# A change to a kernel

A Trainium2 kernel in raw Bass. Each change is traced through the code before it is run; then its result is given, and at the end why.

## The inputs

From the reference program:

~~~python
D_MODEL = 1024
BATCH = 1
SEQ = 256
DEPTH = 2
CTX_LEN = 256
GRID_W = 64
POOL_GROUPS = 4
POOL_WINDOWS = (2, 4, 8, 16)
POOL_GROUP_DIM = 64
POOL_WIDTH = POOL_GROUPS * POOL_GROUP_DIM
NA_HEADS = 4
NA_HEAD_DIM = 64
NA_WIDTH = NA_HEADS * NA_HEAD_DIM
NA_WIN_ROWS = 8
NA_WIN_COLS = 16
NA_QCOLS = 16
NA_KCOLS = NA_QCOLS + NA_WIN_COLS
SGU_GROUPS = 4
SGU_GROUP_DIM = 64
SGU_WIDTH = SGU_GROUPS * SGU_GROUP_DIM
SGU_CHUNK = 128
MLA_HEADS = 4
MLA_Q_RANK = 256
MLA_KV_RANK = 128
MLA_NOPE_DIM = 64
MLA_ROPE_DIM = 32
MLA_V_DIM = 64
MLA_WIDTH = MLA_HEADS * MLA_V_DIM
MLA_SCALE = (MLA_NOPE_DIM + MLA_ROPE_DIM) ** -0.5
ROPE_BASE = 10000.0
ATTN_Q_BLOCK = 128
MIX_WIDTH = POOL_WIDTH + NA_WIDTH + SGU_WIDTH + MLA_WIDTH
IN_A = POOL_WIDTH
IN_B = 3 * NA_WIDTH
IN_C = 2 * SGU_WIDTH
IN_D = MLA_Q_RANK + MLA_KV_RANK + MLA_ROPE_DIM
OFF_B = IN_A
OFF_C = OFF_B + IN_B
OFF_D = OFF_C + IN_C
IN_WIDTH = OFF_D + IN_D
N_EXPERTS = 16
N_EXPERT_GROUPS = 4
TOP_K = 2
D_EXPERT = 256
~~~

The reference program's inputs, by name, type and shape:

~~~text
x: float32 [1, 256, 1024]
c: float32 [1, 1024]
ctx: float32 [1, 256, 1024]
c_ctx: float32 [1024]
ada_w: float32 [2, 1024, 6144]
ada_b: float32 [2, 6144]
norm1_g: float32 [2, 1024]
norm2_g: float32 [2, 1024]
w_in: float32 [2, 1024, 1952]
w_out: float32 [2, 1024, 1024]
pool_w: float32 [2, 4, 64, 64]
pool_s: float32 [2, 256]
na_rpb: float32 [2, 4, 15, 31]
sgu_norm_g: float32 [2, 256]
sgu_w: float32 [2, 4, 128, 128]
sgu_b: float32 [2, 4, 128]
mla_q_norm_g: float32 [2, 256]
mla_w_uq: float32 [2, 256, 384]
mla_kv_norm_g: float32 [2, 128]
mla_w_ukv: float32 [2, 128, 512]
router_w: float32 [1024, 16]
router_b: float32 [16]
moe_w_gate: float32 [2, 16, 1024, 256]
moe_w_up: float32 [2, 16, 1024, 256]
moe_w_down: float32 [2, 16, 256, 1024]
final_g: float32 [1024]
~~~

## The kernel

This version passes the check below. Parts that the changes do not touch are left out, as marked.

~~~python
from contextlib import ExitStack
import numpy as np
import concourse.bass as bass
from concourse import mybir
F32 = mybir.dt.float32
F32R = mybir.dt.float32r
ALU = mybir.AluOpType
ACT = mybir.ActivationFunctionType
AX = mybir.AxisListType
P = 128
D = 1024
KC = D // P
S = 256
T = 2 * S
DEPTH = 2
GRID = 64
ROWS = S // GRID
IN_W = 1952
HEADS = 4
E = 16
FE = 256
SLOTS = P
# ... lines 23 to 32 left out
BW = 256
N_ADA, N_WIN, N_WOUT = 24, 8, 4
# ... lines 35 to 41 left out
C_ID, C_ONE, C_EPS, C_COS, C_SIN, C_FLIP, C_NEGM, C_INV, C_RANK = np.cumsum(
# ... lines 43 to 79 left out
        half, ch = g % 2, g // 2
# ... lines 81 to 85 left out
    for part in range(2 * P // ROPE):
        for half in range(2):
# ... lines 88 to 93 left out
def build(nc, a, out):
    with ExitStack() as ctx:
# ... lines 96 to 175 left out
        N = Region(area_at, area_size)
# ... lines 177 to 180 left out
        nh = N.sb("nh", [P, 2, T])
        I = Region(area_at + 4096, area_size - 4096)
# ... lines 183 to 222 left out
        h_tok = [nc.alloc_sbuf_tensor_at(f"h_tok{i}", [P, 4, D], F32R, offset=h_at + 4 * KC * T * i) for i in range(2)]
        h_full = nc.alloc_sbuf_tensor_at("h_full", [P, 4, D], F32, offset=h_at)
# ... lines 225 to 241 left out
        ident = const[:, C_ID:C_ID + P]
        ones = const[:, C_ONE:C_ONE + P]
        eps = const[:, C_EPS:C_EPS + 1]
        bank = [ctx.enter_context(nc.psum_tensor(f"bank{i}", [P, 512], F32)) for i in range(8)]
# ... lines 246 to 256 left out
        ada_mm, m_row, m_turn, s_mod = sem("ada_mm"), sem("m_row"), sem("m_turn"), sem("s_mod")
# ... lines 258 to 276 left out
        s_const2, s_sel, s_pos, s_more, q_tok, q_ta, q_td = (sem(n) for n in (
            "s_const2", "s_sel", "s_pos", "s_more", "q_tok", "q_ta", "q_td"))
# ... lines 279 to 309 left out
        def quad(q):
            return [(q // QUADS, 4 * (q % QUADS) + g) for g in range(4)]
        W_COLS = [6, 7, 5, 4, 0, 1, 2, 3]
# ... lines 313 to 320 stand in the diff
        ORDER = []
        for l in range(DEPTH):
            w_in_blocks = [(l, N_ADA + b) for b in range(N_WIN)]
            w_out_blocks = [(l, N_ADA + N_WIN + b) for b in range(N_WOUT)]
            order = quad(0) + quad(1) if l == 0 else []
            for n in range(N_WIN):
                order = order + [w_in_blocks[n]]
                if l == 1 and n == 1:
# ... lines 329 to 336 stand in the diff
            return 2 if l < DEPTH - 1 else 1
        def split_index(l, r):
            return blocks_before(l) + l * SPLIT_PER_LAYER + r - N_ADA
        def raw_index(l, r):
            for n in range(DEPTH):
                before = blocks_before(n) + n * N_MOE + sum(len(o) for o in ORDER[:n])
                if (l, r) in ORDER[n]:
                    return before + ORDER[n].index((l, r))
            assert r == N_ADA + N_WIN + N_WOUT
            return blocks_before(l) + l * N_MOE + sum(len(o) for o in ORDER[:l + 1])
# ... lines 347 to 362 left out
        def units_before(l):
            return sum(len(combine_units(n)) for n in range(l))
        X_BANK = [4, 5, 6, 7, 1, 2, 4, 5]
# ... lines 366 to 374 stand in the diff
        def strips(l, c):
            return [2 * s + c % 2 for s in range(2)] if streams(l) == 2 else [c % 4]
        JOBS = 16
        MIX_ORDER = [0, 1, 2, 3, 6, 4, 5, 7]
        MIX_BANK = {0: 0, 1: 1, 4: 7, 5: 2}
# ... lines 380 to 411 left out
            return m, s0, n0 // RAW
        def dealt(tokens, nt, k):
# ... lines 414 to 419 stand in the diff
            return nth(role, e // 2, e % 2)
        def rounds(eng, l, one_round, skip, finish=None, rest=None):
            first = []
            def read_first():
                eng.wait_ge(s_more, l + 1)
                first.append(eng.value_load(more[0:1, 0:1], min_val=0, max_val=1))
# ... lines 426 to 475 left out
        def _(sp):
# ... lines 477 to 484 left out
            def load_block(l, p):
# ... lines 486 to 492 left out
                if r < N_ADA + N_WIN:
                    src, c0 = w_in[bl], W_COLS[r - N_ADA] * BW
                    w = min(BW, IN_W - c0)
                else:
                    src, c0, w = w_out[bl], (r - N_ADA - N_WIN) * BW, BW
                sp.dma_start(raw_of(bl, r)[:, :, 0:w],
                             src[:, c0:c0 + w].rearrange("(k p) n -> p k n", p=P)).then_inc(loaded[n % RAW], 16)
            def small_loads(l):
# ... lines 501 to 509 left out
                for half in range(2):
                    src = bass.AP(pw.tensor, (l * 4 + half) * 4096, [[64, 64], [8192, 2], [1, 64]])
                    sp.dma_start(pool_bd[64 * half:64 * half + 64, :, 64 * half:64 * half + 64], src).then_inc(s_small, 16)
# ... lines 513 to 521 left out
                for half in range(2):
                    src = bass.AP(rp.tensor, (2 * l + half) * HEADS * 6 * P, [[1, GRID], [P, HEADS * 6], [1, GRID]])
                    sp.dma_start(na_bias[64 * half:64 * half + 64, :, :, :].rearrange("p h r c -> p (h r) c"), src).then_inc(s_small, 16)
# ... lines 525 to 528 left out
            for l in range(DEPTH):
# ... lines 530 to 536 left out
                def one_round(k, l=l):
                    m, s0, n0 = round_start(l, k)
                    def load(role, i, j):
# ... lines 540 to 545 left out
                        for part, landed in enumerate((loaded[q], loaded_b[q])):
                            dst = raw[q][:, 4 * part:4 * part + 4, :]
                            if role < 2:
                                src = (w_gate, w_up)[part][l][bass.ds(2 * i + j, 1)]
                                src = src[:, 512 * role:512 * role + 512, :].rearrange("a (p k) n -> p (a k) n", k=4)
                            else:
                                src = w_down[l][bass.ds(2 * i + j, 1)].rearrange("a (f p) n -> p (a f) n", p=P)[:, part, :]
                                dst = dst.rearrange("p k n -> p (k n)")
                            sp.dma_start(dst, src).then_inc(landed, 16)
# ... lines 555 to 562 left out
                    def store_tokens():
                        for half in range(2):
                            cs = slice(half * 512, (half + 1) * 512)
                            sp.wait_ge(q_ta, l * KC + 4 * (half + 1))
                            sp.dma_start(h_rows.rearrange("(t p) d -> p t d", p=P)[:, :, cs], h_full[:, :, cs]).then_inc(h_out, 16)
# ... lines 568 to 611 left out
        def _(pool):
# ... lines 613 to 652 left out
            for l in range(DEPTH):
# ... lines 654 to 690 left out
                pool.wait_ge(s_mod, QUADS * l + 5)
# ... lines 692 to 767 left out
        def _(act):
# ... lines 769 to 771 left out
            def split(l, r):
# ... lines 773 to 787 left out
                act.activation(w_hi[slot][:, :, 0:w], raw[n % RAW][:, :, 0:w], ACT.Copy).then_inc(split_hi, 1)
            def split_part(l, p):
# ... lines 790 to 798 left out
                ins = act.activation(w_hi[slot][:, ks, :], raw[n % RAW][:, ks, :], ACT.Copy)
                ins.then_inc(split_hi if ks.stop == KC else part_hi, 1)
            def norm(i, width, which, l):
                ns = width // S
                if i == 0:
# ... lines 804 to 806 left out
                    act.activation(fold_t[:, :, :].rearrange("p t n -> p (t n)"), bank[6][:, :], ACT.Copy).then_inc(n_fold, 1)
                    act.wait_ge(n_sum, 2)
                elif i % 2:
# ... lines 810 to 817 left out
                else:
# ... lines 819 to 827 left out
                    def fold(t):
                        act.wait_ge(n_suu, before + 2 * t + 2)
                        act.activation(fold_t[:, t, :], bank[2][:, t * P:(t + 1) * P], ACT.Copy).then_inc(n_fold, 1)
# ... lines 831 to 851 left out
                    split(l, N_ADA)
                if which == 1:
                    act.wait_ge(r_sc, l + 1)
# ... lines 855 to 862 stand in the diff
                        if k >= 2:
                            act.wait_ge(q_tok, l * KC + k - 1)
                        for s in range(ns):
                            act.activation(nh[:, k % 2, s * S:(s + 1) * S], nsq[:, k % 4, s * S:(s + 1) * S], ACT.Identity,
# ... lines 867 to 871 left out
                act.wait_ge(s_mod, QUADS * l + 2)
                for k in range(KC):
# ... lines 874 to 880 left out
                    for s in range(ns):
                        act.activation(nh[:, k % 2, s * S:(s + 1) * S], nx[:, k % 2, s * S:(s + 1) * S], ACT.Identity,
                                       bias=mod_of[l][:, s, k:k + 1], scale=amp[:, 0, s, k:k + 1]).then_inc(n_h[i], 1)
                    act.wait_ge(n_h[i], ns * (k + 1))
                    act.activation(h_hi[:, k, 0:width], nh[:, k % 2, 0:width], ACT.Copy).then_inc(n_hi, 1)
# ... lines 886 to 903 left out
            for l in range(DEPTH):
                ns = streams(l)
                nt, width = 2 * ns, ns * S
                if l == 0:
                    for k in range(1, KC, 2):
                        act.wait_ge(s_xt, k + 1)
                        act.activation(x_t[:, k, :], bank[X_BANK[k]][:, :], ACT.Copy).then_inc(s_xev, 1)
# ... lines 911 to 918 left out
                for n in range(N_WIN):
# ... lines 920 to 940 left out
                    if n == 2:
                        act.wait_ge(s_wt, l + 1)
                        act.activation(sgu_wt[:, :, :].rearrange("p g n -> p (g n)"), bank[5][:, :], ACT.Copy).then_inc(s_wte, 1)
# ... lines 944 to 960 left out
                    if n == 6:
                        act.wait_ge(s_up, l * 7 + 5)
                        act.activation(k_mla[0:NOPE, 0, :], bank[4][0:NOPE, :], ACT.Copy)
                        act.activation(k_mla[0:NOPE, 1, :], bank[4][NOPE:P, :], ACT.Copy).then_inc(s_ke, 1)
                    if n == 6:
# ... lines 966 to 968 left out
                        act.activation(bias_hi[:, :, :, :], na_bias[:, :, :, :], ACT.Copy).then_inc(s_bias, 1)
                    if n == 7:
                        act.activation(v_na[:, 0:2, :].rearrange("p t n -> p (t n)"), bank[2][:, :], ACT.Copy).then_inc(proj_ea, 1)
                        act.wait_ge(s_up, l * 7 + 6)
                        act.activation(k_mla[0:NOPE, 2, :], bank[4][0:NOPE, :], ACT.Copy)
                        act.activation(k_mla[0:NOPE, 3, :], bank[4][NOPE:P, :], ACT.Copy).then_inc(s_ke, 1)
                        act.wait_ge(s_up, l * 7 + 7)
                        act.activation(v_mla[:, 0:2, :].rearrange("p t n -> p (t n)"), bank[5][:, :], ACT.Copy)
                        act.activation(v_mla[:, 2:4, :].rearrange("p t n -> p (t n)"), bank[6][:, :], ACT.Copy).then_inc(s_ve, 1)
# ... lines 978 to 981 left out
                for i in range(n_jobs + 2):
# ... lines 983 to 996 left out
                    if i >= 2:
# ... lines 998 to 1002 left out
                        act.activation(prob_t[q % 2][:, 0, 0:nkt, :].rearrange("p k n -> p (k n)"), bank[4][:, 0:nkt * P],
                                       ACT.Copy).then_inc(t_pa, 1)
# ... lines 1005 to 1007 left out
                for c in MIX_ORDER:
                    if c in MIX_BANK:
                        act.wait_ge(m_ps, 4 * l + MIX_PLACE[c])
                        src = bank[MIX_BANK[c]][:, 0:width]
                    else:
                        act.wait_ge(t_o, mixed_by(l, c))
                        src = o_feat[:, c, 0:width]
                    scale = vec[:, V_PS + 2 * l + c:V_PS + 2 * l + c + 1] if c < 2 else 1.0
                    act.activation(h_hi[:, c, 0:width], src, ACT.Identity if c < 2 else ACT.Copy, scale=scale).then_inc(m_hi, 1)
                act.dma_start(const2[:, :], a["const2"]).then_inc(s_const2, 16)
                def split_expert(l, k, role, i, j, last=False):
# ... lines 1019 to 1029 left out
                    act.activation(w_hi[slot][:, :, :], raw[q][:, :, :], ACT.Copy).then_inc(split_hi, 1)
# ... lines 1031 to 1035 left out
                def one_round(k, at_end=None, l=l):
                    m, s0, n0 = round_start(l, k)
                    def rows_out(i, j):
# ... lines 1039 to 1042 left out
                        act.activation(y_sb[par][:, 512:1024], bank[7][:, :], ACT.Copy).then_inc(q_ya, 1)
                    def first_rows(half):
                        act.wait_ge(x_first_mm, half + 1)
                        act.activation(x_row[0][:, half * 512:(half + 1) * 512], bank[6 + half][:, :], ACT.Copy).then_inc(x_first, 1)
# ... lines 1047 to 1056 left out
                    def step(i, j, e):
                        if e is None or 2 <= e < E:
                            rows_out(i, j - 2)
                        if e is None or 1 <= e <= E:
# ... lines 1061 to 1064 left out
                            act.activation(ht_hi[(j - 1) % 2][:, :, :].rearrange("p f n -> p (f n)"), bank[5][:, 0:2 * SLOTS],
                                           ACT.Copy).then_inc(q_th, 1)
# ... lines 1067 to 1099 left out
                def dense_round(k, at_end=None, l=l):
                    m, s0, n0 = round_start(l, k)
                    for e in range(E + 1):
# ... lines 1103 to 1115 left out
                        if e == 1:
                            act.wait_ge(d_tp, k + 1)
                            act.activation(onehot_t[:, 0:2, :].rearrange("p g n -> p (g n)"), bank[6][:, :], ACT.Copy).then_inc(d_ta, 1)
                        if e >= 1:
# ... lines 1120 to 1122 left out
                            act.wait_ge(used, (order(2, e - 3) if e >= 3 else 0) + s0)
                            act.activation(ht_hi[(e - 1) % 2][:, :, :].rearrange("p f n -> p (f n)"), bank[5][:, 0:2 * SLOTS],
                                           ACT.Copy).then_inc(q_th, 1)
# ... lines 1126 to 1129 left out
                        if e < E:
                            act.wait_ge(used, order(1, e) + s0)
# ... lines 1132 to 1135 left out
                def dense_rows(g, k, l=l):
# ... lines 1137 to 1139 left out
                    for n in range(2):
                        if g == 3 and n == 0:
                            act.wait_ge(d_half, k + 1)
                        else:
                            act.wait_ge(used, order(2, 4 * g + 3) + s0)
                        act.activation(y_hi[:, n * 512:(n + 1) * 512], bank[6 + n][:, :], ACT.Copy).then_inc(d_yh, 1)
# ... lines 1146 to 1155 left out
        def _(pe):
# ... lines 1157 to 1172 left out
            def modulate_rows(q, dst, k):
                l, j = quad(q)[k // 2]
                if k % 2 == 0:
                    pe.wait_ge(*landed(raw_index(l, j)))
                for g in range(4):
                    ins = pe.matmul(dst[32 * g:32 * g + 32, 0:BW], c_pad[:, k, :], wide(raw_of(l, j))[:, k % 2, g * BW:(g + 1) * BW],
                                    start=(k == 0), stop=(k == KC - 1))
                if k == KC - 1:
                    ins.then_inc(ada_mm, 1)
# ... lines 1182 to 1184 left out
            def turn(q, dst):
                pe.wait_ge(m_row, q + 1)
                rows = rows_buffer(q)
                for c in range(2):
                    ins = pe.transpose(dst[:, BW + c * P:BW + (c + 1) * P], rows[:, q % 2, c * P:(c + 1) * P], ident)
                ins.then_inc(m_turn, 1)
# ... lines 1191 to 1254 left out
            def tile_row(t):
                pe.wait_ge(n_rstd, roots_before(2) + t + 1)
                pe.transpose(bank[7][:, t * P:(t + 1) * P], rstd[:, t:t + 1].to_broadcast([P, P]), ident).then_inc(n_bc, 1)
# ... lines 1258 to 1265 left out
            for l in range(DEPTH):
                ns = streams(l)
                nt, width = 2 * ns, ns * S
                if l == 0:
# ... lines 1270 to 1278 left out
                    pe.transpose(bank[0][:, 112:N_VEC], raw_vec[1][0:N_VEC - 112, :], ident[0:N_VEC - 112, 0:N_VEC - 112]).then_inc(s_xt, 1)
# ... lines 1280 to 1309 left out
                def after_block(n, l=l):
                    if n == 2:
# ... lines 1312 to 1316 left out
                        if l:
                            pe.wait_ge(s_mod, IN_GAP[1] + 1)
# ... lines 1319 to 1358 left out
                if l == 0:
                    pe.wait_ge(s_mod, 2)
                for n in range(N_WIN):
# ... lines 1362 to 1368 left out
                    b0 = 2 * (n % 2)
# ... lines 1370 to 1401 left out
                    if n in AFTER_BLOCK[l]:
                        q = AFTER_BLOCK[l][n]
                        if q > min(AFTER_BLOCK[l].values()):
                            pe.wait_ge(s_mod, q)
# ... lines 1406 to 1409 left out
                def scores(i, l=l):
# ... lines 1411 to 1420 left out
                    if kind == "na":
# ... lines 1422 to 1426 left out
                        for hd in range(2) if t < 2 else ():
                            s = 2 - 2 * t
                            for part in (bias_hi, bias_lo):
                                ins = pe.matmul(dst[hd][:, 0:S], flip[:, :], part[:, 2 * pair + hd, s:s + 4, :].rearrange("p r c -> p (r c)"),
                                                start=False, stop=(part is bias_lo), skip_group_check=True)
# ... lines 1432 to 1436 left out
                def turn_prob(q, l=l):
# ... lines 1438 to 1440 left out
                    for hd in range(2):
# ... lines 1442 to 1444 left out
                        for kt in range(4 if jobs[q][2] < 2 else 2):
                            ins = pe.transpose(bank[4 + hd][:, kt * P:(kt + 1) * P], prob[q % 3][:, hd, kt * P:(kt + 1) * P], ident)
# ... lines 1447 to 1461 left out
                def mix(c, l=l, nt=nt, width=width):
# ... lines 1463 to 1465 left out
                    else:
                        for t in range(nt):
                            ins = pe.transpose(dst[:, t * P:(t + 1) * P], sgu_v[:, t, (c % 2) * P:(c % 2 + 1) * P], ident)
# ... lines 1469 to 1472 left out
                for i in range(n_jobs + 3):
# ... lines 1474 to 1476 left out
                        turn_prob(i - 2)
                    if i >= 3:
# ... lines 1479 to 1492 stand in the diff
                        mix(4)
                    if i == n_jobs + 1:
# ... lines 1495 to 1504 stand in the diff
                                        start=(c < 4 // ns), stop=(c >= KC - 4 // ns))
                    return ins
                for b in range(N_WOUT):
# ... lines 1508 to 1510 left out
                    for c in range(2):
# ... lines 1512 to 1516 left out
                        if b == N_WOUT - 1 and c == 0:
# ... lines 1518 to 1522 left out
                            for t in range(nt):
                                pe.matmul(bank[0][:, t * E:(t + 1) * E], col[0:E, 56 + t // 2:57 + t // 2].to_broadcast([E, P]),
                                          ident[0:E, 0:E], start=True, stop=True)
# ... lines 1526 to 1561 left out
                                        skip_group_check=True)
                    ins.then_inc(s_pos, 1)
                for k in range(KC):
# ... lines 1565 to 1574 stand in the diff
                    if k < 4:
# ... lines 1576 to 1584 stand in the diff
                        pe.wait_ge(q_p, 1)
                        for t in range(nt):
                            ins = pe.matmul(bank[6 + half][:, :], onehot[:, t, 0:SLOTS].bitcast(F32), h_full[:, t, half * 512:(half + 1) * 512],
                                            start=(t == 0), stop=(t == nt - 1))
                        ins.then_inc(x_first_mm, 1)
                    def row_numbers(i, dst):
                        source = onehot_b if k == 0 and isinstance(i, int) and i == 1 else onehot
                        pe.wait_ge(q_p, i + (m * (E // 2) + 1))
                        for j in range(2):
                            for t in range(nt):
                                ins = pe.matmul(dst[:, 4 * j:4 * j + 4], source[:, t, j * SLOTS:(j + 1) * SLOTS],
# ... lines 1596 to 1598 left out
                    def tokens(i, j, half=None):
# ... lines 1600 to 1603 left out
                        for b in range(2) if half is None else (half,):
                            for c in range(4):
                                ins = pe.transpose(bank[2 * (j % 2) + b][:, c * SLOTS:(c + 1) * SLOTS],
                                                   x_row[j % 2][:, (4 * b + c) * P:(4 * b + c + 1) * P], ident)
# ... lines 1608 to 1622 left out
                    def step(i, j, e):
                        if e is None or e >= 2:
                            down(i, j - 2, e if e is None else e - 2)
                        if e is None or 1 <= e <= E:
# ... lines 1627 to 1630 left out
                            if e == 1 and k == 0:
                                pe.wait_ge(s_mod, IN_NORM[0] + 1)
                            for f in range(2):
                                ins = pe.transpose(bank[5][:, f * P:(f + 1) * P], hid_m[:, f * P:(f + 1) * P], ident)
                            ins.then_inc(q_t, 1)
                        if e is None or 0 < e < E - 1:
                            if j == 1 and (e is None or e < E - 4):
                                pe.wait_ge(i_row, i + (m * (E // 2) + 3))
                            tokens(i, j + 1)
                        if e is None or e < E:
                            for role in range(2):
# ... lines 1642 to 1651 left out
                                if role == 1 and e == 0:
                                    if k == 0:
                                        tokens(0, 0, 1)
                                    pe.wait_ge(i_row, m * (E // 2) + 2)
                                    tokens(i, j + 1)
# ... lines 1657 to 1659 left out
                                for c in range(4 * role, 4 * role + 4):
                                    sl = slice((j % 2) * SLOTS, (j % 2 + 1) * SLOTS)
# ... lines 1662 to 1666 left out
                    if k == 0:
                        pe.wait_ge(q_ta, KC)
                        first_rows(0)
                    row_numbers(0, bank[0])
                    if k == 0:
                        turn(IN_NORM[l], bank[NORM_BANK])
# ... lines 1673 to 1675 left out
                    tokens(0, 0, None if k else 0)
# ... lines 1677 to 1683 left out
                    pe.sem_inc(used, N_MOE * n)
                    for sem_ in (g_hi, g_lo, q_t):
                        pe.sem_inc(sem_, E * n)
# ... lines 1687 to 1692 stand in the diff
                            if part == 1 and i == 1:
# ... lines 1694 to 1703 stand in the diff
                            ins.then_inc((g_hi, g_lo)[part], 1)
                    pe.wait_ge(q_p, DENSE // 2 + k + 1)
                    if k:
                        pe.wait_ge(d_x, KC * k)
                    for e in range(E + 1):
                        if e == E - 1 and at_end:
# ... lines 1710 to 1715 stand in the diff
                                    ins = pe.transpose(bank[6 + g // 2][:, (g % 2) * S + t * P:(g % 2) * S + (t + 1) * P],
                                                       onehot_g[:, t, g * SLOTS:(g + 1) * SLOTS].bitcast(F32), ident)
                            ins.then_inc(d_tp, 1)
# ... lines 1719 to 1724 left out
                        if e >= 1:
# ... lines 1726 to 1731 left out
                            for f in range(2):
                                ins = pe.transpose(bank[5][:, f * P:(f + 1) * P], hid_m[:, f * P:(f + 1) * P], ident)
                            ins.then_inc(q_t, 1)
                        if e < E:
                            for role in range(2):
                                pe.wait_ge(split_lo, order(role, e) + s0)
# ... lines 1738 to 1742 left out
                                for c in range(4 * role, 4 * role + 4):
                                    i, sl = e // 8, slice((e // 4 % 2) * SLOTS, (e // 4 % 2 + 1) * SLOTS)
# ... lines 1745 to 1747 left out
                        if e == 0:
                            pe.wait_ge(s_ga, 1)
                            for g in range(4):
                                for t in range(nt):
                                    ins = pe.matmul(bank[5][:, 4 * g:4 * g + 4], onehot_g[:, t, g * SLOTS:(g + 1) * SLOTS].bitcast(F32),
                                                    gates[:, t, 4 * g:4 * g + 4], start=(t == 0), stop=(t == nt - 1))
                            ins.then_inc(d_gp, 1)
                def dense_down(e, k, l=l):
                    m, s0, n0 = round_start(l, k)
                    pe.wait_ge(split_lo, order(2, e) + s0)
# ... lines 1758 to 1761 left out
                    elif e % 4 == 0:
# ... lines 1763 to 1797 left out
        def _(dve):
# ... lines 1799 to 1803 left out
            def split(l, r):
# ... lines 1805 to 1808 left out
                dve.tensor_tensor(w_lo[slot][:, :, 0:w], raw[n % RAW][:, :, 0:w], w_hi[slot][:, :, 0:w].bitcast(F32),
                                  ALU.subtract).then_inc(split_lo, 1)
# ... lines 1811 to 1821 left out
            def take_rows(q, src):
                dve.wait_ge(ada_mm, q + 1)
                if q >= 2:
                    dve.wait_ge(m_turn, q - 1)
                rows = rows_buffer(q)
                dve.tensor_copy(rows[:, q % 2, :], src[:, 0:BW]).then_inc(m_row, 1)
            def take_modulation(q, src):
                dve.wait_ge(m_turn, q + 1)
                l, v = q // QUADS, q % QUADS
                m = v * KC
                for s in range(2):
                    ins = dve.tensor_tensor(mod_of[l][:, s, m:m + KC].rearrange("p (g c) -> p g c", c=2),
                                            src[:, BW:2 * BW].rearrange("p (c g r) -> p g c r", c=2, r=32)[:, :, :, s],
                                            vec[:, V_ADAB + 48 * l + m:V_ADAB + 48 * l + m + KC].rearrange("p (g c) -> p g c", c=2), ALU.add)
                if v in (1, 4):
                    then(ins)
                    gain = V_N1 if v == 1 else V_N2
                    for s in range(2):
                        ins = dve.scalar_tensor_tensor(amp[:, v // 4, s, :], mod_of[l][:, s, m:m + KC], 1.0,
                                                       vec[:, gain + KC * l:gain + KC * (l + 1)], ALU.add, ALU.mult)
                ins.then_inc(s_mod, 1)
                dve.wait_ge(s_mod, q + 1)
            def norm(i, width, before_modulation=None):
# ... lines 1845 to 1855 left out
                def low(k):
                    dve.wait_ge(n_hi, i // 2 * KC + k + 1)
                    dve.tensor_tensor(h_lo[:, k, 0:width], nh[:, k % 2, 0:width], h_hi[:, k, 0:width].bitcast(F32),
                                      ALU.subtract).then_inc(n_lo, 1)
# ... lines 1860 to 1910 left out
            for l in range(DEPTH):
# ... lines 1912 to 1943 left out
                for n in range(N_WIN):
# ... lines 1945 to 1954 left out
                    if n == 7:
                        dve.wait_ge(s_bias, 3 * l + 2)
                        dve.tensor_tensor(bias_lo[:, :, :, :], na_bias[:, :, :, :], bias_hi[:, :, :, :].bitcast(F32), ALU.subtract).then_inc(s_bias, 1)
# ... lines 1958 to 2015 left out
                    if n in AFTER_BLOCK[l]:
                        take_rows(AFTER_BLOCK[l][n], bank[7])
# ... lines 2018 to 2026 left out
                def low_mix(c):
                    n = MIX_ORDER.index(c)
                    dve.wait_ge(m_hi, l * KC + n + 1)
                    hi = h_hi[:, c, 0:width].bitcast(F32)
                    if c < 2:
                        v0 = V_PS + 2 * l + c
                        ins = dve.scalar_tensor_tensor(h_lo[:, c, 0:width], bank[MIX_BANK[c]][:, 0:width], vec[:, v0:v0 + 1], hi,
                                                       ALU.mult, ALU.subtract)
                    else:
                        src = bank[MIX_BANK[c]][:, 0:width] if c in MIX_BANK else o_feat[:, c, 0:width]
                        ins = dve.tensor_tensor(h_lo[:, c, 0:width], src, hi, ALU.subtract)
                    ins.then_inc(m_lo, 1)
# ... lines 2039 to 2047 stand in the diff
                        for hd in range(2):
                            dve.wait_ge(t_sc, 2 * (j0 + i) + hd + 1)
# ... lines 2050 to 2072 left out
                def add_gated(dc, src, gate, signal):
                    for s in range(ns):
                        sl = slice(s * S, (s + 1) * S)
                        ins = dve.scalar_tensor_tensor(x_t[:, dc, sl], src[:, sl], mod_of[l][:, s, gate * KC + dc:gate * KC + dc + 1], x_t[:, dc, sl],
                                                       ALU.mult, ALU.add)
                    ins.then_inc(signal, 1)
                def split_expert(l, k, role, i, j, last=False):
# ... lines 2080 to 2083 left out
                    dve.tensor_tensor(w_lo[slot][:, :, :], raw[q][:, :, :], w_hi[slot][:, :, :].bitcast(F32), ALU.subtract).then_inc(split_lo, 1)
                def one_hot(pair):
                    for j in range(2):
                        e = 2 * pair + j
                        ins = dve.tensor_tensor((onehot, onehot_b)[pair][:, 0:nt, j * SLOTS:(j + 1) * SLOTS],
                                                const2[:, C2_IOTA:C2_IOTA + SLOTS][:, None, :].to_broadcast([P, nt, SLOTS]),
                                                slot[:, 0:nt, e:e + 1].to_broadcast([P, nt, SLOTS]), ALU.is_equal)
                    ins.then_inc(q_p, 1)
                def row_numbers(k, i, src):
# ... lines 2093 to 2096 left out
                    of_slot = src[:, 0:8].rearrange("p (e n) -> p e n", n=4)
# ... lines 2098 to 2119 left out
                def scaled(k):
                    if k >= 4:
                        dve.wait_ge(n_h[i], ns * (k - 3))
# ... lines 2123 to 2130 stand in the diff
                def take_positions():
                    dve.wait_ge(s_pos, l + 1)
                    then(dve.tensor_copy(placed[:, 0:nt + 1, 0:ne], bank[0][:, 0:(nt + 1) * ne].rearrange("p (t e) -> p t e", e=ne)))
# ... lines 2134 to 2140 left out
                def rows_of_choices():
# ... lines 2142 to 2151 left out
                    then(dve.tensor_tensor(row_of[:, 0:nt, :, 3], ga, row_of[:, 0:nt, :, 2].bitcast(F32), ALU.subtract))
# ... lines 2153 to 2174 left out
                def rank_of_four(values, ranks, scratch, between):
                    then(dve.tensor_copy(ranks, const[:, C_RANK:C_RANK + ranks.shape[1] * 4].rearrange("p (n f) -> p n f", f=4)))
                    for d in range(1, 4):
                        then(dve.tensor_tensor(scratch[:, :, 0:4 - d], values[:, :, 0:4 - d], values[:, :, d:4], ALU.is_ge))
                        then(dve.tensor_tensor(ranks[:, :, d:4], ranks[:, :, d:4], scratch[:, :, 0:4 - d], ALU.add))
                        then(dve.tensor_tensor(ranks[:, :, 0:4 - d], ranks[:, :, 0:4 - d], scratch[:, :, 0:4 - d], ALU.subtract))
# ... lines 2181 to 2195 left out
                    dve.wait_ge(s_sel, l + 1)
                    then(dve.tensor_tensor(four(se), four(rk), by_group, ALU.mult))
                if l < DEPTH - 1:
# ... lines 2199 to 2209 stand in the diff
                    row_numbers(0, 0, bank[0])
# ... lines 2211 to 2216 stand in the diff
                        ins = dve.tensor_scalar(col[:, 60 + k:61 + k], col[:, 60:61], k * SLOTS + 0.5, None, ALU.is_gt)
                    then(ins)
                    dve.tensor_copy(more[:, 0:ROUNDS[l] - 1], col[:, 61:60 + ROUNDS[l]]).then_inc(s_more, 1)
                def one_round(k, at_end=None, l=l):
                    m, s0, n0 = round_start(l, k)
                    def tokens_in(i, j, half=None):
# ... lines 2223 to 2226 left out
                        sl = slice(j % 2 * SLOTS, (j % 2 + 1) * SLOTS)
                        for b in range(2) if half is None else (half,):
                            ins = dve.tensor_tensor(xg_lo[:, 4 * b:4 * b + 4, sl],
                                                    bank[2 * (j % 2) + b][:, :].rearrange("p (c n) -> p c n", n=SLOTS),
                                                    xg_hi[:, 4 * b:4 * b + 4, sl].bitcast(F32), ALU.subtract)
                        ins.then_inc(x_first_lo if half == 0 else x_lo, 1)
                    def step(i, j, e):
                        if e is None or 1 <= e <= E:
                            dve.wait_ge(q_th, 2 * i + (m * E + j))
                            p = (j - 1) % 2
                            dve.tensor_tensor(ht_lo[p][:, :, :].rearrange("p f n -> p (f n)"), bank[5][:, 0:2 * SLOTS],
                                              ht_hi[p][:, :, :].rearrange("p f n -> p (f n)").bitcast(F32), ALU.subtract).then_inc(q_tl, 1)
# ... lines 2239 to 2261 left out
                    if k == 0:
                        take_modulation(IN_NORM[l], bank[NORM_BANK])
# ... lines 2264 to 2276 left out
                def dense_round(k, at_end=None, l=l):
# ... lines 2278 to 2283 left out
                    for e in range(E + 1):
# ... lines 2285 to 2287 left out
                            dense_rows((e - 2) // 4, k)
                        if e < 2:
                            for half in range(2):
# ... lines 2291 to 2297 stand in the diff
                        if e == 1:
                            dve.wait_ge(d_tp, k + 1)
                            dve.tensor_copy(onehot_t[:, 2:4, :].rearrange("p g n -> p (g n)"), bank[7][:, :]).then_inc(d_tb, 1)
                        if e >= 1:
                            p = (e - 1) % 2
                            dve.wait_ge(q_th, DENSE + k * E + e)
                            dve.tensor_tensor(ht_lo[p][:, :, :].rearrange("p f n -> p (f n)"), bank[5][:, 0:2 * SLOTS],
                                              ht_hi[p][:, :, :].rearrange("p f n -> p (f n)").bitcast(F32), ALU.subtract).then_inc(q_tl, 1)
# ... lines 2306 to 2322 left out
                def dense_rows(g, k):
                    dve.wait_ge(d_c, 3 * k + g)
                    for n in range(2):
                        cs = slice(n * 512, (n + 1) * 512)
                        dve.wait_ge(d_yh, 8 * k + 2 * g + n + 1)
                        dve.tensor_tensor(y_lo[:, cs], bank[6 + n][:, :], y_hi[:, cs].bitcast(F32), ALU.subtract).then_inc(d_yl, 1)
# ... lines 2329 to 2353 left out
    for half in range(2):
# ... lines 2355 to 2366 left out
~~~

## The check

Each version is built for the chip and then run in the instruction-level simulator with its race detector on. The run must end, and the outputs must be finite and agree with the reference within bounds. A version can fail by a data race, a semaphore race, a deadlock, NaN or inf, wrong values, a read of memory that it has not written, or a refusal by the build. The simulator fills memory that was never written with NaN and refuses most reads of bytes that still belong to an earlier tile.

## Change 1, to the kernel above

~~~diff
--- before.py
+++ after.py
@@ -313,8 +313,8 @@
         W_SLOT = [0, 1, 2, 0, 1, 0, 1, 0]
         OUT_SLOT = [0, 1, 2, 1]
         AFTER_BLOCK = [{2: 2, 3: 3, 4: 4, 5: 5, 6: 6}, {}]
-        IN_ATTENTION = [7, 11]
-        IN_NORM, NORM_BANK = [8, None], 5
+        IN_ATTENTION = [7, None]
+        IN_NORM, NORM_BANK = [8, 11], 5
         IN_GAP, GAP_BANK = [9, 10], [0, 6]
         SPLIT_AFTER = [{1: (3,)}, {1: (3,), 2: (4,), 3: (5,), 4: (6,), 5: (7,)}]
         SPLIT_FIRST = [{3: 4, 4: 5, 5: 6, 6: 7}, {}]
@@ -329,8 +329,8 @@
                     order = order + quad(IN_GAP[0]) + quad(IN_GAP[1])
                 if n in AFTER_BLOCK[l]:
                     order = order + quad(AFTER_BLOCK[l][n])
-            order = order + quad(IN_ATTENTION[l]) + w_out_blocks
-            ORDER.append(order + quad(IN_NORM[l]) if IN_NORM[l] else order)
+            order = order + (quad(IN_ATTENTION[l]) if IN_ATTENTION[l] else []) + w_out_blocks
+            ORDER.append(order + quad(IN_NORM[l]))
         def rows_buffer(q):
             return norm_row if q in IN_NORM else gap_row if q in IN_GAP else mod_row
         def streams(l):
@@ -366,9 +366,8 @@
         START_BANK = [0, 3]
         FIRST_PART = [3, 1]
         PARTS = 4
-        TOK_BANK = [[4, 6, 1, 2, 3, 4, 7, 2], [4, 5, 6, 1, 2, 3, 7, 4]]
-        LOW_BANK = [4, 0]
-        LOW_FIRST, LOW_LATER = [0, 3, 4, 5], [1, 2, 6, 7]
+        TOK_BANK, PAIR_BANK = [4, 6, 1, 2, 3, 4, 7, 2], [4, 6, 1, 2]
+        HIGH_BANKS, LOW_BANKS = [0, 1, 2, 3], [[4, 6, 7, 5], [0, 1, 2, 3]]
         SPLIT_THIRD = 5
         SQUARE_AT = [0, 1, 2, 3, 1, 2, 3, 1]
         SUM_STEPS = 2
@@ -414,6 +413,10 @@
             return tokens[:, 0:nt, :].rearrange("p t (r c f) -> p t r c f", r=2, c=4)[:, :, k // 4, :, k % 4 * 32:(k % 4 + 1) * 32]
         def turned(src, width):
             return src[:, 0:width].rearrange("p (t f c) -> p t c f", c=4, f=32)
+        def dealt_pair(tokens, j):
+            return tokens[:, 0:2, :].rearrange("p t (r c f) -> p t r c f", r=2, c=4)[:, :, j // 2, :, j % 2 * 64:(j % 2 + 1) * 64]
+        def turned_pair(src):
+            return src[:, :].rearrange("p (t f c) -> p t c f", c=4, f=64)
         def gate_up(block, c):
             return block[:, :, :].rearrange("p (r c) n -> p r c n", r=2)[:, :, c, :]
         def order(role, e):
@@ -855,8 +858,10 @@
                     act.activation(score[:, 0:width // P, :], score[:, 0:width // P, :], ACT.Sigmoid).then_inc(r_sg, 1)
                     def high(k):
                         act.wait_ge(q_tok, l * KC + k + 1)
-                        tokens = h_full if l < DEPTH - 1 else h_tok[0]
-                        act.activation(dealt(tokens, width // P, k), turned(bank[TOK_BANK[l][k]], width), ACT.Copy).then_inc(q_ta, 1)
+                        if l < DEPTH - 1:
+                            act.activation(dealt(h_full, width // P, k), turned(bank[TOK_BANK[k]], width), ACT.Copy).then_inc(q_ta, 1)
+                        elif k % 2:
+                            act.activation(dealt_pair(h_tok[0], k // 2), turned_pair(bank[PAIR_BANK[k // 2]]), ACT.Copy).then_inc(q_ta, 1)
                     act.wait_ge(s_mod, QUADS * l + 5)
                     for k in range(KC):
                         act.wait_ge(n_x, i * KC + k + 1)
@@ -1479,14 +1484,15 @@
                         values(i - 3)
                     if i == 0 and 7 in AFTER_BLOCK[l]:
                         turn(AFTER_BLOCK[l][7], bank[7])
-                    if i == 1:
+                    if i == 1 and IN_ATTENTION[l]:
                         pe.wait_ge(s_mod, IN_ATTENTION[l])
                         modulate(IN_ATTENTION[l], bank[7])
-                    if i == 2:
+                    if i == 2 and IN_ATTENTION[l]:
                         turn(IN_ATTENTION[l], bank[7])
                     if i == n_jobs:
                         pe.wait_ge(s_pool, l + 1)
-                        pe.wait_ge(s_mod, IN_ATTENTION[l] + 1)
+                        if IN_ATTENTION[l]:
+                            pe.wait_ge(s_mod, IN_ATTENTION[l] + 1)
                         pe.wait_ge(t_ex, 2 * (j0 + n_jobs - 1))
                         mix(0)
                         mix(1)
@@ -1495,10 +1501,9 @@
                         pe.wait_ge(t_ex, 2 * (j0 + n_jobs))
                         mix(5)
                 def norm_step(k, l=l):
-                    if IN_NORM[l]:
-                        if k == 0:
-                            pe.wait_ge(s_mod, IN_NORM[l])
-                        modulate_rows(IN_NORM[l], bank[NORM_BANK], k)
+                    if k == 0:
+                        pe.wait_ge(s_mod, IN_NORM[l])
+                    modulate_rows(IN_NORM[l], bank[NORM_BANK], k)
                 def router_strips(c, l=l, ns=ns):
                     for s, g in enumerate(strips(l, c)):
                         ins = pe.matmul(bank[1][32 * g:32 * g + E, 0:S], rwa[:, c, s, :], x_t[:, c, s * S:(s + 1) * S],
@@ -1565,10 +1570,14 @@
                     pe.wait_ge(n_h[2 * l + 1], ns * (k + 1))
                     if k == 6:
                         pe.wait_ge(n_x, (2 * l + 2) * KC)
-                    if TOK_BANK[l][k] in TOK_BANK[l][0:k]:
-                        pe.wait_ge(q_td if l == DEPTH - 1 else q_ta, TOK_BANK[l].index(TOK_BANK[l][k]) + 1)
+                    if l < DEPTH - 1 and TOK_BANK[k] in TOK_BANK[0:k]:
+                        pe.wait_ge(q_ta, TOK_BANK.index(TOK_BANK[k]) + 1)
                     for t in range(nt):
-                        ins = pe.transpose(bank[TOK_BANK[l][k]][:, t * P:(t + 1) * P], nh[:, k % 2, t * P:(t + 1) * P], ident)
+                        if l < DEPTH - 1:
+                            dst = bank[TOK_BANK[k]][:, t * P:(t + 1) * P]
+                        else:
+                            dst = bank[PAIR_BANK[k // 2]][:, 2 * t * P + k % 2 * P:2 * t * P + (k % 2 + 1) * P]
+                        ins = pe.transpose(dst, nh[:, k % 2, t * P:(t + 1) * P], ident)
                     ins.then_inc(q_tok, 1)
                     if k == KC - 3:
                         positions()
@@ -1576,9 +1585,9 @@
                         norm_step(4 + k)
                 def wait_copies(part, half, l=l):
                     if part == 0:
-                        pe.wait_ge(q_ta, l * KC + 4 * (half + 1))
+                        pe.wait_ge(q_ta, l * KC + 2 * (half + 1))
                     else:
-                        pe.wait_ge(q_td, KC)
+                        pe.wait_ge(q_td, 4)
                 def one_round(k, at_end=None, l=l, nt=nt):
                     m, s0, n0 = round_start(l, k)
                     def first_rows(half):
@@ -1687,6 +1696,7 @@
                 def dense_round(k, at_end=None, l=l, nt=nt):
                     m, s0, n0 = round_start(l, k)
                     def gather(i, part):
+                        banks = LOW_BANKS[i] if part == 1 else HIGH_BANKS
                         for half in range(2):
                             if k == 0 and i == 0:
                                 wait_copies(part, half)
@@ -1694,10 +1704,11 @@
                                 pe.wait_ge(x_hi, DENSE + 4 * k + 2 * i + half + 1)
                             elif i == 1:
                                 pe.wait_ge(x_hi, DENSE + 4 * k + half + 1)
-                            b0 = LOW_BANK[i] if part == 1 else 0
                             for c in range(4 * half, 4 * half + 4):
+                                if k == 0 and banks[c // 2] == NORM_BANK and c % 2 == 0:
+                                    pe.wait_ge(s_mod, IN_NORM[l] + 1)
                                 for t in range(nt):
-                                    ins = pe.matmul(bank[b0 + c // 2][:, (c % 2) * 2 * SLOTS:(c % 2 + 1) * 2 * SLOTS],
+                                    ins = pe.matmul(bank[banks[c // 2]][:, (c % 2) * 2 * SLOTS:(c % 2 + 1) * 2 * SLOTS],
                                                     h_tok[part][:, t, c * P:(c + 1) * P],
                                                     onehot_g[:, t, 2 * i * SLOTS:(2 * i + 2) * SLOTS],
                                                     start=(t == 0), stop=(t == nt - 1))
@@ -1710,6 +1721,8 @@
                             at_end()
                         if e < 2:
                             gather(e, 0)
+                        if e == 0 and k == 0:
+                            turn(IN_NORM[l], bank[NORM_BANK])
                         if e == 1:
                             for g in range(4):
                                 for t in range(nt):
@@ -2039,9 +2052,9 @@
                 for i in range(n_jobs + 2):
                     if i == 1 and 7 in AFTER_BLOCK[l]:
                         take_modulation(AFTER_BLOCK[l][7], bank[7])
-                    if i == 2:
+                    if i == 2 and IN_ATTENTION[l]:
                         take_rows(IN_ATTENTION[l], bank[7])
-                    if i == 3:
+                    if i == 3 and IN_ATTENTION[l]:
                         take_modulation(IN_ATTENTION[l], bank[7])
                     if i < n_jobs:
                         nk = T if jobs[i][2] < 2 else S
@@ -2123,8 +2136,8 @@
                     dve.tensor_tensor(nsq[:, k % 4, 0:width], x_t[:, k, 0:width], bank[7][:, 0:width], ALU.mult).then_inc(n_x, 1)
                 def low(k):
                     dve.wait_ge(q_ta, l * KC + k + 1)
-                    dve.tensor_tensor(dealt(h_tok[1], nt, k), turned(bank[TOK_BANK[l][k]], width),
-                                      dealt(h_tok[0], nt, k).bitcast(F32), ALU.subtract).then_inc(q_td, 1)
+                    dve.tensor_tensor(dealt_pair(h_tok[1], k), turned_pair(bank[PAIR_BANK[k]]),
+                                      dealt_pair(h_tok[0], k).bitcast(F32), ALU.subtract).then_inc(q_td, 1)
                 se, sl, ro, ga = sel[:, 0:nt, :], slot[:, 0:nt, :], row[:, 0:nt, :], gates[:, 0:nt, :]
                 rk, cm = rank[:, 0:nt, :], cmp[:, 0:nt, :]
                 ne = E if l < DEPTH - 1 else 4
@@ -2199,11 +2212,12 @@
                     rows_of_choices()
                     take_positions()
                 else:
-                    for k in LOW_FIRST:
-                        low(k)
+                    low(0)
+                    low(1)
                     take_positions()
-                    for k in LOW_LATER:
-                        low(k)
+                    low(2)
+                    low(3)
+                    take_rows(IN_NORM[l], bank[NORM_BANK])
                 if l < DEPTH - 1:
                     one_hot(1)
                     take_rows(IN_NORM[l], bank[NORM_BANK])
@@ -2211,6 +2225,8 @@
                 else:
                     gates_of_tokens()
                 split_expert(l, 0, 1, 0, 0)
+                if l == DEPTH - 1:
+                    take_modulation(IN_NORM[l], bank[NORM_BANK])
                 def further_rounds_and_rows(l=l, nt=nt, ne=ne, se=se, cm=cm, ro=ro, ga=ga):
                     then(dve.tensor_reduce(col[:, 60:61], placed[:, nt, 0:ne], AX.X, ALU.max))
                     for k in range(1, ROUNDS[l]):
@@ -2291,7 +2307,7 @@
                                 dve.wait_ge(g_lo, DENSE + 4 * k + 2 * e + half + 1)
                                 for b in range(2):
                                     ins = dve.tensor_copy(pair_lo[e][:, 4 * half + 2 * b:4 * half + 2 * b + 2, :].rearrange("p k n -> p (k n)"),
-                                                          bank[LOW_BANK[e] + 2 * half + b][:, :])
+                                                          bank[LOW_BANKS[e][2 * half + b]][:, :])
                                 ins.then_inc(x_lo, 1)
                             if k == 0 and e == 0:
                                 further_rounds_and_rows()
~~~

### Trace

1. Hunks in order.
 - Constants: quad 11 moves from `IN_ATTENTION` to `IN_NORM` (bank 5).
 - `ORDER`: quad 11 now follows the w_out blocks of layer 1.
 - `PAIR_BANK` [4,6,1,2], `HIGH_BANKS` [0,1,2,3] and `LOW_BANKS` replace the layer-1 `TOK_BANK` row, `LOW_BANK`, `LOW_FIRST` and `LOW_LATER`.
 - `dealt_pair` and `turned_pair` are new views.
 - ACT `high`: layer 1 copies at odd k only (q_ta).
 - PE and DVE attention steps: guarded by `IN_ATTENTION[l]`.
 - PE `norm_step`: unconditional.
 - PE token transposes: layer 1 writes pair banks; its q_td reuse wait is gone.
 - `wait_copies`: q_ta 2*(half+1), q_td 4.
 - `gather`: bank lists and an s_mod wait for bank 5.
 - PE dense round: `turn` after `gather(0,0)`.
 - DVE: `low` by pairs, reordered around `take_positions`; `take_rows` and `take_modulation` added; low readout by `LOW_BANKS`.

2. Are the pair views the same permutation? The transpose for k, t fills columns `2*t*P + k%2*P` onward. For column q of chunk k, `turned_pair` gives c = q%4 and f = (k%2)*32 + q//4. `dealt_pair(j=k//2)` puts that at r = k//4 and f = (j%2)*64 + (k%2)*32 + q//4, which is (k%4)*32 + q//4. For k=5: r=1, f base 32; the old `dealt(5)` had r=1, base 32. For k=0 and k=7 the bases are 0 and 96 as before. Shapes are [P,2,4,64] on both sides. ACT and DVE each have one PSUM input and SBUF output, which is legal. Same values.

3. Do the q_ta counts meet? Layer 0 posts 8. Layer 1 posts at k=1,3,5,7, so 9 to 12. `low(k)` waits 8+k+1, so 9 to 12. `wait_copies(0,·)` waits 10 and 12. Layer 0's `store_tokens` waits 4 and 8, unchanged. q_td is incremented by `low` alone, which runs only in layer 1: four increments against `wait_ge(q_td, 4)`. All reachable.

4. Is a bank reused among the transposes? k=0,1 write bank 4, k=2,3 bank 6, k=4,5 bank 1, k=6,7 bank 2. No bank returns, so no reuse wait is needed. `high(1)` waits q_tok ≥ 10, after both bank 4 writes. `low(0)` waits q_ta 9, so ACT and DVE do not meet in bank 4. The Trainium skill's PSUM page says any two of these engines on one bank and quadrant collide, even at disjoint columns, so this separation matters; here it holds.

5. Does quad 11 start in time? `norm_step(0)` in layer 1 waits s_mod ≥ 11, and quads 9 and 10 are taken in the layer 1 gap. `norm_row` index is 11%2 = 1; `take_rows` waits m_turn ≥ 10, already posted. The `norm` scaling needs s_mod ≥ 6+5 = 11, which does not include quad 11. The raw order total per layer is unchanged; the slot release waits and the placement of `norm_row` are left out.

6. Bank 5: `take_rows` reads columns 0:256 after ada_mm 12, then PE `turn` writes columns 256:512 after m_row 12, and `take_modulation` reads after m_turn 12. The low gather reaches bank 5 at c=6, since `LOW_BANKS[0][3]` is 5, and waits s_mod ≥ 12 there. That closes the bank.

7. Which waits order `gather(0,0)` after the readers of the pair banks? It writes `HIGH_BANKS`: half 0 covers c=0..3, banks 0 and 1; half 1 covers banks 2 and 3. Bank 1 holds pair 2 and bank 2 holds pair 3. The printed waits before it are `pe.wait_ge(q_p, DENSE // 2 + k + 1)` and `pe.wait_ge(q_ta, l * KC + 2 * (half + 1))`. The x_hi waits belong to i == 1. No q_td wait stands there for part 0.

8. Half 0 waits q_ta ≥ 10, so pairs 0 and 1 only. Bank 1 is read by ACT for q_ta 11. That copy may be ordered through the n_h wait of the k=7 transpose, if `high(5)` is issued before the last `nh`; the line placing `high` is left out. Half 1 waits 12, so ACT's read of bank 2 is covered.

9. The DVE reads remain: `low(2)` reads bank 1 and `low(3)` bank 2. q_ta says nothing about either. Only q_p could order them, and only if its increment follows `low(3)`. The line that builds `onehot_g` and posts q_p for the dense round is left out.

10. The printed code narrows the place. The old sequence ran `LOW_FIRST` = 0,3,4,5 (banks 4,1,2,3), then `take_positions`, then `LOW_LATER` = 1,2,6,7 (banks 5,6,7,4). Chunks 1 and 2 were transposed before 3 to 5, yet were deferred; exactly the chunks in the high gather's banks 1 to 3 went ahead. That fits a one-hot signal posted with `take_positions`. Layer 0 agrees: only `one_hot(1)` is printed after `take_positions`. After the change `low(0)` and `low(1)` precede it, while `low(2)` and `low(3)` follow it.

11. Could q_p instead be posted at the head of DVE `dense_round`? Then DVE would first sit in `take_modulation`, waiting m_turn 12, while PE's `turn` follows `gather(0,0)`, which waits for that q_p. That is a cycle. So the signal must come before `take_modulation`. It is safe for banks 1 and 2 only if posted between `low(3)` and there, as inside `gates_of_tokens`; but PE waits for the gates separately, by `pe.wait_ge(s_ga, 1)`, after the first gather.

12. With the signal in `take_positions`, PE after q_p and q_ta 10 runs the half 0 matmuls into bank 1 while DVE may still be reading it in `low(2)`. Half 1 has q_ta 12 but no order against `low(3)` in bank 2. The later `q_td ≥ 4` wait guards part 1 only, after the overwrite.

13. The rest: the removed s_mod wait before `mix(0)` in layer 1 guarded bank 7's modulation, which is no longer there. The low readout banks match the gather's lists for e=0 and e=1.

14. Weighing: layout, counts and bank 5 close. The open place is `HIGH_BANKS` over `PAIR_BANK` banks 1 and 2, with DVE reads moved behind `take_positions`. A data race in PSUM is the likeliest first failure; a deadlock follows if q_p is posted in the dense round, and a pass if a hidden line posts it after `low(3)`.

Verdict before the run: it fails with a data race (chance of passing: 35 in 100).

### Result

The version failed with a data race.

~~~text
PsumBankConflict: PSUM bank conflict (core 0): PE WRITE(bank1) and the earlier DVE READ(bank1) both use PSUM bank 1, partitions 0-31, and nothing orders them: the earlier instruction is DVE instruction #643 and engine PE is only synchronized with DVE instructions through #642.
Prior Instruction I-14435 : DVE TensorTensor wait:S[q_ta]>=11 out=[dt.float32r@h_tok1_157_set+512:[[4096, 128], [1024, 2], [128, 4], [1, 64]]] in=[dt.float32@bank1_set:[[512, 128], [256, 2], [1, 4], [4, 64]], dt.float32@h_tok0_156_set+512:[[4096, 128], [1024, 2], [128, 4], [1, 64]]] op=AluOpType.subtract  update:S[q_td]++1
Current Instruction I-10553 :  PE Matmult out=[dt.float32@bank1_set:[[512, 128], [1, 256]]] in=[dt.float32r@onehot_g_143_set:[[1024, 128], [1, 256]], dt.float32r@h_tok0_156_set+256:[[4096, 128], [1, 128]]] start_tensor_calc=True stop_tensor_calc=False tile_size=(128, 128) tile_position=(0, 0) 
~~~

## Trying a fix

Steps 9 and 12 found this. DVE #643, waiting `q_ta` >= 11, is `low(2)` reading bank 1; PE, ordered only through #642, overwrites it in `gather(0, 0)`. `low(3)` in bank 2 is exposed likewise. Part 0 needs `q_td` 3, then 4.

~~~diff
--- before.py
+++ after.py
@@ -1587,4 +1587,5 @@
                     if part == 0:
                         pe.wait_ge(q_ta, l * KC + 2 * (half + 1))
+                        pe.wait_ge(q_td, 3 + half)
                     else:
                         pe.wait_ge(q_td, 4)
~~~

`q_td` 3 follows `low(2)`, and that read waited for ACT's copy at `q_ta` 11, so bank 1 is free of both readers; 4 does the same for bank 2. DVE reaches both lows before it waits on `turn`, so no cycle appears. All four increments come in DVE order. What remains is a second fault in the moved quad 11: its `norm_row` space or raw slot releases, in left-out lines. Chance of passing: 66 in 100.

The patched version passed the check.

The pass confirms that waits on `q_td`, posted by the reader itself, order the gather after `low(2)` and `low(3)`; the patched version was not run on a chip. The patch cures the fault and keeps the change. The half 0 wait also holds back the bank 0 matmuls; it could stand at c=2. The wait for bank 2 was not tested alone. The second fault that the forecast feared around quad 11 did not show.

## Why change 1 failed

The rule that decides the case is the simulator's and, on the Trainium skill's PSUM page, the chip's: two engines in one bank and quadrant must be ordered. Here `q_ta` counts ACT copies that do not wait for the DVE reads, so it does not show that DVE has read. A chip is exposed to harm: the page reports `PSUM_COLLISION` and wrong reads, and the matmul overwrites data still to be read. Before the change `LOW_FIRST` had banks 1 to 3 read before `take_positions`, likely ahead of the `q_p` signal.

The trace in hindsight. Steps 9 and 12 decided it and hold: no wait of part 0 covered the DVE reads.

Step 10 is false in "exactly the chunks in the high gather's banks 1 to 3 went ahead": `LOW_FIRST` also held chunk 0, in bank 4, so four chunks went ahead.

Recounting bears out `q_ta` 9 to 12 with waits 10 and 12, and the thresholds of 12 for quad 11.

Steps 9 to 11 rested on left-out `q_p` lines, and step 10 inferred their place. The result settles that `low(2)` is not ordered by them. The message does not name `low(3)`; the same order likely exposes it. Whether ACT's bank 1 copy was ordered in the failing version, as step 8 asks, stays open; in the patched version it is, since `low(2)` waits for that copy.

To carry over. When PSUM readouts are moved behind a signal that the next matmul waits for, match each readout's bank against the banks that matmul overwrites, and check that a counter of another engine's copies is not taken as proof that this reader has finished, unless those copies are themselves ordered after the reader.
